# A change to a kernel

A Trainium2 kernel in raw Bass. Each change is traced through the code before it is run; then its result is given, and at the end why.

## The inputs

From the reference program:

~~~python
D_MODEL = 1024
BATCH = 1
SEQ = 512
DEPTH = 1
GRID_W = 64
CTX_LEN = 256
N_MIXERS = 4
EPS = 1e-6
N_MOD = 6
FNET_GROUPS = 4
FNET_GROUP_DIM = D_MODEL // FNET_GROUPS
NA_HEADS = 16
NA_HEAD_DIM = D_MODEL // NA_HEADS
NA_WIN_ROWS = 8
NA_WIN_COLS = 16
SG_CHUNK = 128
SG_GROUPS = 4
SG_DIM = D_MODEL
SG_GROUP_DIM = SG_DIM // SG_GROUPS
ATT_HEADS = 16
ATT_KV_HEADS = 4
ATT_GROUP = ATT_HEADS // ATT_KV_HEADS
ATT_HEAD_DIM = D_MODEL // ATT_HEADS
ATT_Q_BLOCK = 128
ROPE_THETA = 10000.0
FFN_DIM = 2816
FFN_CONV = 3
MIX_WIDTH = D_MODEL
RWKV_WIDTH = MIX_WIDTH // 2
POOL_WIDTH = MIX_WIDTH - RWKV_WIDTH
HEAD_SIZE = 64
N_HEADS = RWKV_WIDTH // HEAD_SIZE
D_DECAY_LORA = max(32, int(round(1.8 * RWKV_WIDTH ** 0.5 / 32)) * 32)
D_AAA_LORA = max(32, int(round(1.8 * RWKV_WIDTH ** 0.5 / 32)) * 32)
D_GATE_LORA = max(32, int(round(0.6 * RWKV_WIDTH ** 0.8 / 32)) * 32)
POOL_WINDOWS = (2, 4, 8, 16)
N_POOL_GROUPS = len(POOL_WINDOWS)
RWKV_COLS = sum(SPLIT_SIZES[:6])
def setup_inputs(seed=0):
    out = dict(first_inputs(seed))
    for name, value in second_inputs(seed + 1).items():
        if name != "x":
            out[name + "_2"] = value
    return out
def setup_inputs(seed=0):
    import zlib
    import numpy as np
    out = dict(_drawn_inputs(seed))
    spreads = {}
    factors = {'b_mod': 4.217,
     'g_norm_mix': 8.0,
     'g_norm_ffn': 7.515,
     'b_ffn_conv': 38.191,
     'w_lora_up_2': 7.835,
     'a0_2': 4.908,
     'ln_b_2': 8.0,
     'k_k_2': 3.08}
    for name, (base, spread) in spreads.items():
        noise = np.random.default_rng([zlib.crc32(name.encode()), seed]).standard_normal(out[name].shape)
        drawn = base * np.exp(spread * noise) if base else spread * noise
        out[name] = jnp.asarray(drawn.astype(out[name].dtype))
    for name, factor in factors.items():
        out[name] = (out[name] * factor).astype(out[name].dtype)
    return out
~~~

## The kernel

This version passes the check below. Parts that the changes do not touch are left out, as marked.

~~~python
from contextlib import ExitStack
import numpy as np
import concourse.bass as bass
from concourse import mybir
P = 128
T = 512
D = 1024
KT = D // P
F = 2816
FT = F // P
TT_ = T // P
FG = 256
NCOS = T // 2 + 2
NSIN = T // 2
NF = NCOS + NSIN
RW = 512
HS = 64
PAIRS = RW // P
CH = 64
NCH = T // CH
NCP = NCH // 2
EPS = 1e-6
GN_EPS = 64e-5
L2_EPS = 1e-12
KAPPA = float(np.exp(-0.5))
WINDOWS = (2, 4, 8, 16)
PADW = 16
LEVELS = (1, 2, 4, 8, 16, 32)
IN_STARTS_RW = [1536, 1600] + [s + P * p for p in range(PAIRS) for s in (512, 0, 1024)]
IN_STARTS = IN_STARTS_RW + [1696 + P * g for g in range(len(WINDOWS))]
U_DFT = 0
U_FNET = 1
U_UP0 = U_FNET + KT
# ... lines 34 to 36 left out
U_IN = U_DN1 + FT
U_OUT = U_IN + len(IN_STARTS)
U_UP2 = U_OUT + KT
U_DN2 = U_UP2 + 2 * FT
NU = U_DN2 + FT
RING = 4
AHEAD = 3
VEC = {}
NVEC = 0
# ... lines 46 to 51 left out
NCONST = 3 * P + len(WINDOWS) * PADW
NMASK = 4 * P + len(LEVELS) * P + P
INVERT = range(2, len(LEVELS) + 1)
LAST = len(LEVELS)
def fnet_bank(m):
    return 6 if m == 0 else (m - 1) % 4
class Buffers:
    def __init__(self, bank, MB, MK, TT, T, U, X, AA, BT, KT, VT, MT, GH, S, RP, y, ysq, OV, sd):
        self.bank, self.MB, self.MK, self.TT, self.T = bank, MB, MK, TT, T
        self.U, self.X, self.AA, self.BT, self.KT, self.VT = U, X, AA, BT, KT, VT
        self.MT, self.GH, self.S, self.RP, self.y, self.ysq, self.OV, self.sd = MT, GH, S, RP, y, ysq, OV, sd
def _per_level(inner, outer):
    return [x.format(n=n) for n in INVERT for x in inner + (outer if n < LAST else [])]
PE_STEPS = (["tA", "tB", "tK", "tV"] + [f"L{i}" for i in range(NCP)] + [f"K{i}" for i in range(NCP)] + ["t1a", "t1b"]
# ... lines 66 to 68 left out
VE_STEPS = (["tB"] + [f"L{i}" for i in range(NCP)] + [f"K{i}" for i in range(NCP)] + ["D1a", "D1b", "t1b"]
# ... lines 70 to 72 left out
AC_STEPS = (["tA", "tK", "tV", "t1a"] + _per_level(["U{n}a", "U{n}b"], ["t{n}a"])
            + ["AV", "GHa", "OV", "sq", "sd", "affine"])
PO_STEPS = [f"X{n}" for n in INVERT]
def at(steps, pair, name):
    return pair // 2 * len(steps) + steps.index(name) + 1
LAG = 14
def in_turns(pair_program, closing):
    def lane(q):
        for p in range(q, PAIRS, 2):
            yield from pair_program(p)
    even, odd, after_even = lane(0), lane(1), closing()
    for _ in range(LAG):
        next(even)
    for _ in even:
        next(odd)
    for _ in odd:
        next(after_even, None)
    for _ in after_even:
        pass
def build(nc, a_vec, a_const, a_mask, a_x, a_xt, a_cs, a_wmod, a_w, a_lora, a_pool, out):
    f32, f32r = mybir.dt.float32, mybir.dt.float32r
    ACT = mybir.ActivationFunctionType
    ALU = mybir.AluOpType
    MUL, ADD, SUB, MAX = ALU.mult, ALU.add, ALU.subtract, ALU.max
    with ExitStack() as ctx:
        lo_edge = (nc.sbuf_base + 63) // 64 * 64
        place = [lo_edge]
        def reserve(n_floats):
            o = place[0]
            place[0] += (4 * n_floats + 31) // 32 * 32
            return o
        def view(name, shape, offset, dt=f32):
            return nc.alloc_sbuf_tensor_at(name, shape, dt, offset=offset)
        def fresh(name, shape, dt=f32):
            return view(name, shape, reserve(int(np.prod(shape[1:]))), dt)
        raw = fresh("raw", [P, RING, D])
        o_whi, o_wlo = reserve(RING * D), reserve(RING * D)
        w_hi = view("w_hi", [P, RING, D], o_whi, f32r)
        w_lo = view("w_lo", [P, RING, D], o_wlo, f32r)
        xT = fresh("xT", [P, KT, T])
        o_act = reserve(2 * KT * T)
        act_hi = view("act_hi", [P, KT, T], o_act, f32r)
        act_lo = view("act_lo", [P, KT, T], o_act + 4 * KT * T, f32r)
        o_hid = reserve(2 * FT * T)
        hid_hi = view("hid_hi", [P, FT * T], o_hid, f32r)
        hid_lo = view("hid_lo", [P, FT * T], o_hid + 4 * FT * T, f32r)
        o_misc = reserve(3 * D)
        o_acc = reserve(D)
        sumsq = fresh("sumsq", [P, T])
        o_rstd = reserve(T)
        rstd = view("rstd", [P, T], o_rstd)
        vec = fresh("vec", [P, NVEC])
        const = fresh("const", [P, NCONST])
# ... lines 126 to 128 left out
        ident, ones, bones = const[:, 0:P], const[:, P:2 * P], const[:, 2 * P:3 * P]
        inv_count = const[:, 3 * P:]
        c_silu, gain, sh_dc = small[:, 0:8], small[:, 8:16], small[:, 16:24]
        x_ss, gain2, one_minus_ka, g_both = small[:, 24:28], small[:, 28:36], small[:, 36:40], small[:, 40:48]
        y_dc = small[:, 48:56]
        def v(name, i=0, n=1):
            return vec[:, VEC[name] + i:VEC[name] + i + n]
        def mod(which, m):
            return mods[:, which * KT + m:which * KT + m + 1]
        SH1, SC1, GT1, SH2, SC2, GT2 = range(6)
# ... lines 139 to 146 left out
        sq_buf = view("sq_buf", [P, KT, T], o_hid)
        sq_mid = view("sq_mid", [P, KT, T], o_hid + 4 * KT * T)
        wm_ring = view("wm_ring", [P, 3, D], o_misc)
        mod_acc = view("mod_acc", [P, D], o_acc)
        junk = view("junk", [P, D], o_hid + 4 * FT * T + 4 * TT_ * (D + NF))
        g_buf = view("g_buf", [P, 2, T], o_misc)
        u_buf = view("u_buf", [P, 2, T], o_misc + 4 * 2 * T)
        t_buf = view("t_buf", [P, 2, T], o_hid + 4 * 8 * T)
        a_buf = view("a_buf", [P, 2, T], o_hid + 4 * 10 * T)
        o_tb = o_misc + 4 * 4 * T
        def tiles(name, first, n=1):
            return view(name, [P, n, T], o_hid + 4 * T * first)
        rAR = view("rAR", [P, 2, PAIRS, T], o_hid)
# ... lines 160 to 175 left out
        def half_set(n, **places):
            def w(name, shape):
                return view(f"{name}{n}", shape, places[name])
            return Buffers(
                MB=w("MB", [P, NCP, 4, P]), MK=w("MK", [P, NCP, 4, P]), TT=w("TT", [P, NCP, 2, P]),
                T=w("T", [P, NCP, 2, P]), U=w("U", [P, NCP, 2, P]), X=w("X", [P, NCP, 2, P]), AA=w("AA", [P, NCP, 2, P]),
                BT=w("BT", [P, T]), KT=w("KT", [P, T]), VT=w("VT", [P, T]),
                MT=w("MT", [P, NCH, P]), GH=w("GH", [P, 2, 2 * NCP, HS]),
                S=view(f"S{n}", [P, NCH, P], places["U"]), RP=view(f"RP{n}", [P, T], places["X"]),
                y=view(f"y{n}", [P, T], places["BT"]), ysq=view(f"ysq{n}", [P, T], places["VT"]),
                OV=view(f"OV{n}", [P, T], places["AA"]), sd=view(f"sd{n}", [P, T], places["AA"] + 4 * T), bank=4 * n)
        t4 = 4 * T
        sets = [half_set(0, MB=o_act, MK=o_act + 4 * t4, MT=o_act + 8 * t4, GH=o_act + 10 * t4, TT=o_hid + 32 * t4, T=o_hid + 34 * t4, U=o_hid + 36 * t4,
                         X=o_hid + 38 * t4, AA=o_hid + 40 * t4, BT=o_act + 12 * t4, KT=o_act + 13 * t4, VT=o_act + 14 * t4),
                half_set(1, MB=o_whi, MK=o_whi + 4 * t4, MT=o_wlo + 2 * t4, GH=o_wlo, TT=o_wlo + 6 * t4, T=o_wlo + 4 * t4, U=o_hid + 42 * t4,
                         X=o_misc, AA=o_misc + 2 * t4, BT=o_misc + 4 * t4, KT=o_act + 15 * t4, VT=o_rstd)]
# ... lines 192 to 195 left out
        ps = ctx.enter_context(nc.psum_tensor("ps", [P, 8, T], f32))
        sems = {}
        def sem(name):
            if name not in sems:
                sems[name] = ctx.enter_context(nc.semaphore(name))
            return sems[name]
        raw_full = [sem(f"raw_full{i}") for i in range(RING)]
        wm_full = [sem(f"wm_full{i}") for i in range(3)]
        hi_done, lo_done = sem("hi_done"), sem("lo_done")
        unit_used = sem("unit_used")
        for n in ("loaded_vec", "loaded_const", "loaded_cs", "loaded_xt", "loaded_lora", "loaded_masks"):
# ... lines 207 to 210 left out
        def step_waits(eng, p):
            def on(sems_, steps):
                return lambda name: eng.wait_ge(sems_[p % 2], at(steps, p, name))
            return on(tensor_step, PE_STEPS), on(vector_step, VE_STEPS), on(scalar_step, AC_STEPS), on(pool_step, PO_STEPS)
        def ffn_sems(s):
            return {n: sem(f"f{s}_{n}") for n in ("gate_read", "act_in", "silu", "val_read", "hid", "hid_hi", "hid_lo", "c1", "c2",
                                                  "down_tile", "x_new", "nx_hi", "nx_sq", "nx_lo", "nx_sum", "stat", "sd", "rstd")}
        @block.sync
        def _(sp):
            sp.dma_start(vec[:, :], a_vec).then_inc(sem("loaded_vec"), 16)
            for t in range(TT_):
                sp.dma_start(x_tok[:, t, :], a_x[t * P:(t + 1) * P, :]).then_inc(sem(f"loaded_x{t}"), 16)
            sp.dma_start(cs_raw[:, :, :], a_cs).then_inc(sem("loaded_cs"), 16)
            sp.dma_start(const[:, :], a_const).then_inc(sem("loaded_const"), 16)
            def load_unit(u, slot, turn):
                sp.dma_start(raw[:, slot, :], a_w[u]).then_inc(raw_full[slot], 16)
            def load_wm(i):
                if i >= 3:
                    sp.wait_ge(sem("wm_used"), i - 2)
                sp.dma_start(wm_ring[:, i % 3, :], a_wmod[i]).then_inc(wm_full[i % 3], 16)
            u = 0
            for i in range(6 * KT):
                load_wm(i)
                if i == 3:
                    sp.dma_start(xT[:, :, :], a_xt).then_inc(sem("loaded_xt"), 16)
                if i in (10, 16, 17, 18) or (i > 19 and i % 3 == 0):
                    if u >= RING:
                        sp.wait_ge(lo_done, u - RING + 1)
                    load_unit(u, u % RING, 0)
                    u += 1
            def load_through(first, last):
                n = first
                while n % RING and n < last:
                    sp.wait_ge(lo_done, n - RING + 1)
                    load_unit(n, n % RING, 0)
                    n += 1
                turns = (last - n) // RING
                if turns > 1:
                    with sp.Fori(0, turns) as i:
                        for j in range(RING):
                            sp.wait_ge(lo_done, i * RING + (n + j - RING + 1))
                            sp.dma_start(raw[:, j, :], a_w[bass.ds(i * RING + (n + j), 1)].rearrange("a p n -> p (a n)")).then_inc(raw_full[j], 16)
                    n += turns * RING
                while n < last:
                    sp.wait_ge(lo_done, n - RING + 1)
                    load_unit(n, n % RING, 0)
                    n += 1
            load_through(u, U_UP0 + 8)
            sp.wait_ge(sem("mod_mm"), 6)
            sp.dma_start(lora[:, :, :], a_lora[:, 0:2, :]).then_inc(sem("loaded_lora"), 16)
            sp.dma_start(g_lora[:, :], a_lora[:, 2, :]).then_inc(sem("loaded_lora"), 16)
            sp.dma_start(w_pool[:, :, :], a_pool).then_inc(sem("loaded_lora"), 16)
            load_through(U_UP0 + 8, U_OUT + 2)
            sp.wait_ge(sem("za_read"), PAIRS)
            sp.wait_ge(ffn_sems(1)["stat"], 1)
            sp.dma_start(mask4[:, :], a_mask[:, 0:4 * P]).then_inc(sem("loaded_masks"), 16)
            sp.dma_start(mask_lv[:, :, :], a_mask[:, 4 * P:].rearrange("p (l t) -> p l t", t=P)).then_inc(sem("loaded_masks"), 16)
            load_through(U_OUT + 2, NU)
            for m in range(KT):
                sp.wait_ge(sem("y_out"), m + 1)
                sp.dma_start(out[m * P:(m + 1) * P, :], act_out[:, m, :]).then_inc(sem("stored"), 16)
            sp.wait_ge(sem("stored"), 16 * KT)
        @block.gpsimd
        def _(pool):
            def low(u, slot):
                pool.wait_ge(hi_done, u + 1)
                nc.gpsimd.tensor_tensor(w_lo[:, slot, :], raw[:, slot, :], w_hi[:, slot, :].bitcast(f32), SUB).then_inc(lo_done, 1)
            def low_through(first, last):
                assert first % RING == 0
                with pool.Fori(0, (last - first) // RING) as i:
                    for j in range(RING):
                        low(i * RING + (first + j), j)
                for u in range(first + (last - first) // RING * RING, last):
                    low(u, u % RING)
# ... lines 285 to 287 left out
                def step(ins):
                    n_chain[0] += 1
                    ins.then_inc(sem("pool_chain"), 1)
                    pool.wait_ge(sem("pool_chain"), n_chain[0])
# ... lines 292 to 317 left out
                def did(name, ins):
                    n_step[p % 2] += 1
                    assert at(PO_STEPS, p, name) == n_step[p % 2]
                    ins.then_inc(pool_step[p % 2], 1)
                yield
                yield
                def joining(n):
                    if n == 2:
                        ve_did(f"L{NCP - 1}")
                    else:
                        pe_did(f"U{n - 1}b")
                    for c in range(NCP):
                        ins = nc.gpsimd.tensor_tensor(b.X[:, c, :, :], b.MB[:, c, 0:2, :], mask_lv[:, n - 1:n, :].to_broadcast([P, 2, P]), MUL)
                        if c < NCP - 1:
                            n_chain[0] += 1
                            ins.then_inc(sem("pool_chain"), 1)
                    did(f"X{n}", ins)
# ... lines 335 to 346 left out
            def closing():
                nonlocal u_next
                for name in ("GHb", "Nb", f"S{NCH - 2}", f"S{NCH - 2}"):
                    yield
                    pool.wait_ge(tensor_step[1], at(PE_STEPS, PAIRS - 1, name))
                    low(u_next, u_next % RING)
                    u_next += 1
# ... lines 354 to 360 left out
        def _(act):
            def after(s, n):
                act.wait_ge(s, n)
            def high(u, slot, turn, first=False):
                act.wait_ge(raw_full[slot], 16 * (turn + 1))
                if not first:
                    act.wait_ge(unit_used, u - RING + 1)
                nc.scalar.activation(w_hi[:, slot, :], raw[:, slot, :], ACT.Copy).then_inc(hi_done, 1)
            def high_n(u):
                if u < NU:
                    high(u, u % RING, u // RING, u < RING)
            n_chain = [0]
            def chain(ins):
                n_chain[0] += 1
                ins.then_inc(a_chain, 1)
                act.wait_ge(a_chain, n_chain[0])
# ... lines 377 to 390 left out
                after(sem("seq_mm"), m + 1)
# ... lines 392 to 401 left out
                after(sem("chan_mm"), t + 1)
# ... lines 403 to 405 left out
            def squares(s_new, s_sq, m, dst, ready=None):
                after(s_new, m + 1)
                if ready is not None:
                    after(*ready)
                nc.scalar.activation(dst, xT[:, m, :], ACT.Square).then_inc(s_sq, 1)
            for m in range(KT):
                high_n(U_FNET + m + AHEAD)
                squares(sem("x0_new"), sem("x0_sq"), m, sumsq[:, :] if m == 0 else sq_buf[:, m, :])
            def root(s_stat, s_sd):
                after(s_stat, 1)
                nc.scalar.activation(rstd[:, :], ps[:, 6, :], ACT.Sqrt, bias=v("eps"), scale=1.0 / D).then_inc(s_sd, 1)
            root(sem("x0_stat"), sem("x0_sd"))
            for m in range(KT):
# ... lines 419 to 423 left out
                nc.scalar.activation(act_hi[:, m, :], a_buf[:, m % 2, :], ACT.Copy).then_inc(sem("a_hi"), 1)
            def ffn(stage, u_up, u_dn):
                s = ffn_sems(stage)
                def up_pair(i, first):
                    for q in range(2):
                        j = 2 * i + q
                        for h in range(2):
                            off = u_up + 2 * q + h + AHEAD
                            high(4 * i + off, off % RING, i + off // RING)
                        if stage == 0:
                            act.wait_ge(unit_used, u_up + 2 * j + 1)
                            if not first:
                                act.wait_ge(s["hid_lo"], j - 1)
                            nc.scalar.activation(g_buf[:, q, :], ps[:, 2 * q, :], ACT.Identity, bias=b_conv(j), scale=tap(1, j)).then_inc(s["c1"], 1)
                        act.wait_ge(s["act_in"], j + 1)
                        nc.scalar.activation(g_buf[:, q, :], g_buf[:, q, :], ACT.Silu).then_inc(s["silu"], 1)
                        act.wait_ge(s["hid"], j + 1)
                        nc.scalar.activation(hid_hi[:, bass.ds(j * T, T)], g_buf[:, q, :], ACT.Copy).then_inc(s["hid_hi"], 1)
                up_pair(0, True)
                with act.Fori(1, FT // 2) as i:
                    up_pair(i, False)
                for kt in range(FT):
                    high_n(u_dn + kt + AHEAD)
            def b_conv(j):
                return vec[:, bass.ds(VEC["b_conv"] + j, 1)]
            def tap(k, j):
                return vec[:, bass.ds(VEC["conv"] + k * FT + j, 1)]
            def next_input(s, m, g):
                after(s["x_new"], m + 1)
                nc.scalar.activation(act_hi[:, m, :], xT[:, m, :], ACT.Copy, scale=v(g, m)).then_inc(s["nx_hi"], 1)
                nc.scalar.activation(sumsq[:, :] if m == 0 else sq_buf[:, m, :], xT[:, m, :], ACT.Square).then_inc(s["nx_sq"], 1)
            after(sem("wm_used"), 6 * KT)
            ffn(0, U_UP0, U_DN0)
            s0 = ffn_sems(0)
            after(sem("g_both"), 1)
            for m in range(KT):
                after(s0["x_new"], m + 1)
                nc.scalar.activation(act_hi[:, m, :], xT[:, m, :], ACT.Copy, scale=g_both[:, m:m + 1]).then_inc(s0["nx_hi"], 1)
                nc.scalar.activation(sumsq[:, :] if m == 0 else sq_buf[:, m, :], xT[:, m, :], ACT.Square).then_inc(s0["nx_sq"], 1)
                nc.scalar.activation(sq_mid[:, m, :], xT[:, m, :], ACT.Square, scale=v("g_mid", m)).then_inc(s0["nx_sq"], 1)
            after(s0["stat"], 1)
            nc.scalar.activation(sumsq[:, :], ps[:, 6, :], ACT.Sqrt, bias=v("eps"), scale=1.0 / D).then_inc(s0["sd"], 1)
            after(sem("mid_ms"), 1)
            nc.scalar.activation(rstd[:, :], rstd[:, :], ACT.Sqrt).then_inc(sem("mid_sd"), 1)
            ffn(1, U_UP1, U_DN1)
            s1 = ffn_sems(1)
# ... lines 470 to 502 left out
                def did(name, ins):
                    n_step[p % 2] += 1
                    assert at(AC_STEPS, p, name) == n_step[p % 2], name
                    ins.then_inc(scalar_step[p % 2], 1)
                def copy(name, dst, bank, *pattern, **sizes):
                    pe_did(name)
                    src = ps[:, b.bank + bank, :]
                    did(name, nc.scalar.activation(dst, src.rearrange(*pattern, **sizes) if pattern else src, ACT.Copy))
                def squares_out(name, dst, half, bank):
                    copy(name, dst[:, slice(0, 2) if half == "a" else slice(2, 4), :, :], bank, "q (c h t) -> q c h t", c=2, h=2)
# ... lines 513 to 546 left out
            def mix_hi(p):
                nc.scalar.activation(act_hi[:, p, :], rG[:, p, :], ACT.Copy).then_inc(sem("mix_hi"), 1)
            def pool_hi(g):
                after(sem("pool_mm"), g + 1)
                nc.scalar.activation(act_hi[:, PAIRS + g, :], ps[:, g, :], ACT.Copy, scale=v("pool_scale", g)).then_inc(sem("pool_hi"), 1)
# ... lines 552 to 586 left out
        def _(ve):
            after = ve.wait_ge
            count = {}
            def chain(ins, name=None):
                s = v_chain if name is None else sem(name)
                count[name] = count.get(name, 0) + 1
                ins.then_inc(s, 1)
                ve.wait_ge(s, count[name])
            def tt(o, a, b, op, name=None):
                chain(nc.vector.tensor_tensor(o, a, b, op), name)
            def stt(o, a, s, b, op0, op1, name=None):
                chain(nc.vector.scalar_tensor_tensor(o, a, s, b, op0, op1), name)
            def tsc(o, a, s1, s2, op0, op1, name=None):
                chain(nc.vector.tensor_scalar(o, a, s1, s2, op0, op1), name)
            after(sem("x_sd"), 1)
# ... lines 602 to 607 left out
            after(sem("c_silu"), 1)
            def wm(i):
                vv, k = divmod(i, KT)
                after(wm_full[i % 3], 16 * (i // 3 + 1))
                if k == 0:
                    if vv:
                        after(sem("mod_mm"), vv)
                    tsc(mod_acc[:, :], wm_ring[:, i % 3, :], c_silu[:, 0:1], None, MUL, ALU.bypass, "wm_used")
                else:
                    stt(mod_acc[:, :], wm_ring[:, i % 3, :], c_silu[:, k:k + 1], mod_acc[:, :], MUL, ADD, "wm_used")
            def mod_out(vv):
                after(sem("mod_mm"), vv + 1)
                tt(mods[:, vv * KT:(vv + 1) * KT], ps[:, 7, vv * KT:(vv + 1) * KT], v("b_mod", vv * KT, KT), ADD, "mod_read")
            for vv in (SH1, SC1):
                for k in range(KT):
                    wm(vv * KT + k)
                mod_out(vv)
            stt(gain, mods[:, SC1 * KT:(SC1 + 1) * KT], 1.0, v("g_mix", 0, KT), ADD, MUL)
            tsc(sh_dc, mods[:, SH1 * KT:(SH1 + 1) * KT], float(T), None, MUL, ALU.bypass)
            after(sem("y_raw"), 2 * KT)
# ... lines 628 to 634 left out
            def f_low(t):
                after(sem("f_hi"), t + 1)
                tt(act_lo[:, t, :], f_buf[:, t % 2, :], act_hi[:, t, :].bitcast(f32), SUB, "f_lo")
# ... lines 638 to 664 left out
            def inverse(s_sd, name):
                after(s_sd, 1)
                ve.wait_ge(s_sd, 1)
                chain(nc.vector.reciprocal(rstd[:, :], rstd[:, :]), name)
            inverse(sem("x0_sd"), "x0_rstd")
            def a_low(m):
                after(sem("a_hi"), m + 1)
                tt(act_lo[:, m, :], a_buf[:, m % 2, :], act_hi[:, m, :].bitcast(f32), SUB, "a_lo")
# ... lines 673 to 676 left out
                if m:
                    a_low(m - 1)
            a_low(KT - 1)
            for k in range(KT):
                wm(GT2 * KT + k)
            def ffn(stage, u_up):
                s = ffn_sems(stage)
                def tap(k, j):
                    return vec[:, bass.ds(VEC["conv"] + k * FT + j, 1)]
                def up_pair(i, first):
                    for q in range(2):
                        j = 2 * i + q
                        gate, val, g, u_ = ps[:, 2 * q, :], ps[:, 2 * q + 1, :], g_buf[:, q, :], u_buf[:, q, :]
                        if stage == 0:
                            ve.wait_ge(s["c1"], j + 1)
                            nc.vector.scalar_tensor_tensor(g[:, 1:T], gate[:, 0:T - 1], tap(0, j), g[:, 1:T], MUL, ADD).then_inc(s["c2"], 1)
                            ve.wait_ge(s["c2"], j + 1)
                            nc.vector.scalar_tensor_tensor(g[:, 0:T - 1], gate[:, 1:T], tap(2, j), g[:, 0:T - 1], MUL, ADD).then_inc(s["act_in"], 1)
                            ve.wait_ge(s["silu"], j + 1)
                            ve.wait_ge(unit_used, u_up + 2 * j + 2)
                            nc.vector.tensor_tensor(g, val, g, MUL).then_inc(s["hid"], 1)
                        else:
                            ve.wait_ge(unit_used, u_up + 2 * j + 1)
                            if not first:
                                ve.wait_ge(s["hid_lo"], j - 1)
                            nc.vector.tensor_tensor(g, gate, rstd[:, :], MUL).then_inc(s["act_in"], 1)
                            ve.wait_ge(unit_used, u_up + 2 * j + 2)
                            nc.vector.tensor_tensor(u_, val, rstd[:, :], MUL).then_inc(s["val_read"], 1)
                            ve.wait_ge(s["silu"], j + 1)
                            ve.wait_ge(s["val_read"], j + 1)
                            nc.vector.tensor_tensor(g, g, u_, MUL).then_inc(s["hid"], 1)
                        ve.wait_ge(s["hid_hi"], j + 1)
                        nc.vector.tensor_tensor(hid_lo[:, bass.ds(j * T, T)], g, hid_hi[:, bass.ds(j * T, T)].bitcast(f32), SUB).then_inc(s["hid_lo"], 1)
                up_pair(0, True)
                if stage == 0:
                    mod_out(GT2)
                if stage == 1:
                    ve.wait_ge(ffn_sems(0)["sd"], 1)
                    chain(nc.vector.reciprocal(sumsq[:, :], sumsq[:, :]))
                    for m in range(KT):
                        stt(xT[:, m, :], xT[:, m, :], v("g_mid", m), sumsq[:, :], MUL, MUL)
                with ve.Fori(1, FT // 2) as i:
                    up_pair(i, False)
                ve.wait_ge(s["hid_lo"], FT)
            def next_x(stage, scale, g):
                s, f = ffn_sems(stage), f"f{stage}_"
                gains = g_both if stage == 0 else None if g is None else v(g, 0, KT)
                def low(m):
                    after(s["nx_hi"], m + 1)
                    stt(act_lo[:, m, :], xT[:, m, :], gains[:, m:m + 1], act_hi[:, m, :].bitcast(f32), MUL, SUB, f + "nx_lo")
                for m in range(KT):
                    after(s["down_tile"], m + 1)
                    stt(xT[:, m, :], ps[:, m, :], mod(GT2, m) if scale is None else scale, xT[:, m, :], MUL, ADD, f + "x_new")
                    if gains is not None and m:
                        low(m - 1)
                if gains is not None:
                    low(KT - 1)
                if stage == 0:
                    for m in range(1, KT):
                        after(s["nx_sq"], 2 * m + 1)
                        tt(sumsq[:, :], sumsq[:, :], sq_buf[:, m, :], ADD, f + "nx_sum")
                    for m in range(1, KT):
                        after(s["nx_sq"], 2 * m + 2)
                        tt(sq_mid[:, 0, :], sq_mid[:, 0, :], sq_mid[:, m, :], ADD, "mid_sum")
                    after(s["sd"], 1)
                    tsc(rstd[:, :], ps[:, 6, :], EPS / D, EPS * EPS, MUL, ADD)
                    after(sem("mid_stat"), 1)
                    stt(rstd[:, :], ps[:, 7, :], 1.0 / D, rstd[:, :], MUL, ADD, "mid_ms")
                    after(sem("mid_sd"), 1)
                    chain(nc.vector.reciprocal(rstd[:, :], rstd[:, :]), f + "rstd")
                    return
                for m in range(1, KT):
                    after(s["nx_sq"], m + 1)
                    tt(sumsq[:, :], sumsq[:, :], sq_buf[:, m, :], ADD, f + "nx_sum")
                inverse(s["sd"], f + "rstd")
# ... lines 752 to 760 left out
            def shifted(i, dst):
                after(unit_used, U_IN + i + 1)
                pad = pads[:, i % 2, :]
                tt(pad[:, 1:T + 1], ps[:, i % 4, :], rstd[:, :], MUL)
                tt(diff[:, :], pad[:, 0:T], pad[:, 1:T + 1], SUB)
                stt(dst, diff[:, :], v("mu", i), pad[:, 1:T + 1], MUL, ADD, "in_read")
# ... lines 767 to 803 left out
                def did(name, ins):
                    n_step[p % 2] += 1
                    assert at(VE_STEPS, p, name) == n_step[p % 2], name
                    ins.then_inc(vector_step[p % 2], 1)
                def bank(k, n=1):
                    return ps[:, b.bank + k, :]
                def bank4(k):
                    return bank(k).rearrange("q (c h t) -> q c h t", c=2, h=2)
# ... lines 812 to 883 left out
            def mix_lo(p):
                after(sem("mix_hi"), p + 1)
                tt(act_lo[:, p, :], rG[:, p, :], act_hi[:, p, :].bitcast(f32), SUB, "mix_lo")
            def pool_lo(g):
                after(sem("pool_hi"), g + 1)
                stt(act_lo[:, PAIRS + g, :], ps[:, g, :], v("pool_scale", g), act_hi[:, PAIRS + g, :].bitcast(f32), MUL, SUB, "pool_lo")
            def closing():
# ... lines 891 to 899 left out
                yield
                ve.wait_ge(tensor_step[1], at(PE_STEPS, PAIRS - 1, "Nb"))
                pool_lo(3)
            in_turns(pair, closing)
# ... lines 904 to 919 left out
        def _(pe):
            after = pe.wait_ge
            def three(o, wh, wl, xh, xl, start, stop):
                nc.tensor.matmul(o, wh, xh, start=start, stop=False)
                nc.tensor.matmul(o, wh, xl, start=False, stop=False)
                return nc.tensor.matmul(o, wl, xh, start=False, stop=stop)
            def blk(slot, b):
                return w_hi[:, slot, b * P:(b + 1) * P], w_lo[:, slot, b * P:(b + 1) * P]
            def mod_columns(vv):
                after(sem("wm_used"), KT * (vv + 1))
                for m in range(KT):
                    last = nc.tensor.matmul(ps[:, 7, vv * KT + m:vv * KT + m + 1], mod_acc[:, m * P:(m + 1) * P], ones[:, 0:1], start=True, stop=True)
                last.then_inc(sem("mod_mm"), 1)
            after(sem("cs_lo"), 1)
            for m in range(KT):
# ... lines 935 to 937 left out
                for bank, c0, n in ((b, 0, NCOS), (b + 1, NCOS, NSIN)):
                    for k in range(TT_):
                        after(sem("xn_lo"), k + 1)
                        w = slice(k * D + m * P, k * D + (m + 1) * P)
                        x = slice(k * NF + c0, k * NF + c0 + n)
                        last = three(ps[:, bank, 0:n], xn_hi[:, w], xn_lo[:, w], cs_hi[:, x], cs_lo[:, x], k == 0, k == TT_ - 1)
                last.then_inc(sem("seq_mm"), 1)
            after(sem("loaded_const"), 16)
            mod_columns(SH1)
            mod_columns(SC1)
            after(lo_done, U_DFT + 1)
            for t in range(KT):
# ... lines 950 to 954 left out
                for f, c0, n in ((0, 0, NCOS), (1, NCOS, NSIN)):
                    for kk in range(2):
                        x = slice((2 * g + kk) * NF + c0, (2 * g + kk) * NF + c0 + n)
                        last = three(ps[:, b + f, 0:n], *blk(0, 4 * f + 2 * kk + mm), y_hi[:, x], y_lo[:, x], kk == 0, kk == 1)
                last.then_inc(sem("chan_mm"), 1)
            after(sem("chan_mm"), KT)
            pe.sem_inc(unit_used, 1)
            def unit_by_output(u, slot, bank, ready=None):
                after(lo_done, u + 1)
                for k in range(KT):
                    if ready is not None:
                        after(ready, k + 1)
                    last = three(ps[:, bank, :], *blk(slot, k), act_hi[:, k, :], act_lo[:, k, :], k == 0, k == KT - 1)
                last.then_inc(unit_used, 1)
            for m in range(KT):
                if m >= 4:
                    after(sem("x0_new"), m - 3)
                unit_by_output(U_FNET + m, (U_FNET + m) % RING, fnet_bank(m), sem("f_lo") if m == 0 else None)
                if m == 2:
                    mod_columns(GT1)
                if m == 5:
                    mod_columns(SH2)
            mod_columns(SC2)
            def stat(s_sum, n, s_stat, bank=6, sums=sumsq[:, :]):
                after(s_sum, n)
                nc.tensor.matmul(ps[:, bank, :], ones, sums, start=True, stop=True).then_inc(s_stat, 1)
            stat(sem("x0_sum"), KT - 1, sem("x0_stat"))
            def ffn(stage, u_up, u_dn, ready, mid):
                s = ffn_sems(stage)
                def up_pair(i, first):
                    for q in range(2):
                        j = 2 * i + q
                        for h in range(2):
                            off = u_up + 2 * q + h
                            if not first:
                                if stage == 0:
                                    pe.wait_ge(s["act_in"] if h == 0 else s["hid"], j - 1)
                                else:
                                    pe.wait_ge(s["act_in"] if h == 0 else s["val_read"], j - 1)
                            unit_by_output(4 * i + off, off % RING, 2 * q + h, ready if first and q == 0 and h == 0 else None)
                        if first and q == 0:
                            mid()
                up_pair(0, True)
                with pe.Fori(1, FT // 2) as i:
                    up_pair(i, False)
                def down(kt, u, slot, x, start, stop, signal=True):
                    after(lo_done, u + 1)
                    after(s["hid_lo"], kt + 1)
                    for m in range(KT):
                        last = three(ps[:, m, :], *blk(slot, m), hid_hi[:, x], hid_lo[:, x], start, stop)
                    last.then_inc(unit_used, 1)
                after(lo_done, u_dn + 1)
                for m in (4, 5, 6, 7, 0, 1, 2, 3):
                    if m == 0:
                        after(s["hid"], FT)
                    last = three(ps[:, m, :], *blk(u_dn % RING, m), hid_hi[:, 0:T], hid_lo[:, 0:T], True, False)
                last.then_inc(unit_used, 1)
                for kt in range(1, 4):
                    down(kt, u_dn + kt, (u_dn + kt) % RING, slice(kt * T, (kt + 1) * T), False, False)
                with pe.Fori(1, (FT - 2) // 4) as i:
                    for j in range(4):
                        down(4 * i + j, 4 * i + (u_dn + j), (u_dn + j) % RING, bass.ds((4 * i + j) * T, T), False, False)
                after(lo_done, u_dn + FT)
                after(s["hid_lo"], FT)
                for m in range(KT):
                    for kt in (FT - 2, FT - 1):
                        x = slice(kt * T, (kt + 1) * T)
                        last = three(ps[:, m, :], *blk((u_dn + kt) % RING, m), hid_hi[:, x], hid_lo[:, x], False, kt == FT - 1)
                    last.then_inc(s["down_tile"], 1)
                after(s["down_tile"], KT)
                pe.sem_inc(unit_used, 2)
            ffn(0, U_UP0, U_DN0, sem("a_lo"), lambda: mod_columns(GT2))
            s0, s1, s2 = (ffn_sems(i) for i in range(3))
            def mid_stats():
                after(s0["x_new"], KT)
                stat(s0["nx_sum"], KT - 1, s0["stat"])
                stat(sem("mid_sum"), KT - 1, sem("mid_stat"), 7, sq_mid[:, 0, :])
# ... lines 1032 to 1070 left out
                def did(name, ins):
                    n_step[p % 2] += 1
                    assert at(PE_STEPS, p, name) == n_step[p % 2], name
                    ins.then_inc(tensor_step[p % 2], 1)
                def bank(k):
                    return ps[:, b.bank + k, :]
# ... lines 1077 to 1100 left out
                def systems(half):
                    c0 = 0 if half == "a" else 2
                    return [(c, h, slice(((c - c0) * 2 + h) * P, ((c - c0) * 2 + h + 1) * P)) for c in (c0, c0 + 1) for h in range(2)]
                def flip(n, k0):
                    for k, half in enumerate("ab"):
                        ve_did(f"D{n}{half}")
                        for c, h, o in systems(half):
                            last = nc.tensor.transpose(bank(k0 + k)[:, o], b.TT[:, c, h, :], ident)
                        did(f"t{n}{half}", last)
# ... lines 1110 to 1227 left out
def _columns(a):
    return np.asarray(a).reshape(-1, P).T
def _by_output(w):
    return w.reshape(KT, P, -1, P).transpose(2, 1, 0, 3).reshape(-1, P, D)
# ... lines 1232 to 1250 left out
def kernel(**inputs):
# ... lines 1252 to 1265 left out
    def gated(a, b):
        return np.stack([_by_output(a), _by_output(b)], 1).reshape(-1, P, D)
# ... lines 1268 to 1286 left out
    args = [nc.dram_tensor(k, a.shape, mybir.dt.from_np(a.dtype), kind="ExternalInput").ap() for k, a in arrays.items()]
    result = nc.dram_tensor("result", (D, T), mybir.dt.float32, kind="ExternalOutput").ap()
# ... lines 1289 to 1292 left out
~~~

## The check

Each version is built for the chip and then run in the instruction-level simulator with its race detector on. The run must end, and the outputs must be finite and agree with the reference within bounds. A version can fail by a data race, a semaphore race, a deadlock, NaN or inf, wrong values, a read of memory that it has not written, or a refusal by the build. The simulator fills memory that was never written with NaN and refuses most reads of bytes that still belong to an earlier tile.

## Change 1, to the kernel above

~~~diff
--- before.py
+++ after.py
@@ -54,7 +54,17 @@
 INVERT = range(2, len(LEVELS) + 1)
 LAST = len(LEVELS)
 def fnet_bank(m):
-    return 6 if m == 0 else (m - 1) % 4
+    return (m + 6) % 7
+def wm_places():
+    last, turns, res = {}, {}, []
+    for i in range(6 * KT):
+        n = i % 7 if i < 2 * KT else (i - 2 * KT) % 7 if i < 5 * KT else 11 + i % 4
+        if n > 2 and 2 * KT <= i < 5 * KT:
+            n += 4
+        turns[n] = turns.get(n, 0) + 1
+        res.append((n, turns[n], last.get(n)))
+        last[n] = i
+    return res
 class Buffers:
     def __init__(self, bank, MB, MK, TT, T, U, X, AA, BT, KT, VT, MT, GH, S, RP, y, ysq, OV, sd):
         self.bank, self.MB, self.MK, self.TT, self.T = bank, MB, MK, TT, T
@@ -109,7 +119,8 @@
         o_whi, o_wlo = reserve(RING * D), reserve(RING * D)
         w_hi = view("w_hi", [P, RING, D], o_whi, f32r)
         w_lo = view("w_lo", [P, RING, D], o_wlo, f32r)
-        xT = fresh("xT", [P, KT, T])
+        o_x = reserve(KT * T)
+        xT = view("xT", [P, KT, T], o_x)
         o_act = reserve(2 * KT * T)
         act_hi = view("act_hi", [P, KT, T], o_act, f32r)
         act_lo = view("act_lo", [P, KT, T], o_act + 4 * KT * T, f32r)
@@ -118,8 +129,9 @@
         hid_lo = view("hid_lo", [P, FT * T], o_hid + 4 * FT * T, f32r)
         o_misc = reserve(3 * D)
         o_acc = reserve(D)
-        sumsq = fresh("sumsq", [P, T])
-        o_rstd = reserve(T)
+        o_sums = reserve(2 * T)
+        sumsq = view("sumsq", [P, T], o_sums)
+        o_rstd = o_sums + 4 * T
         rstd = view("rstd", [P, T], o_rstd)
         vec = fresh("vec", [P, NVEC])
         const = fresh("const", [P, NCONST])
@@ -147,7 +159,11 @@
         sq_buf = view("sq_buf", [P, KT, T], o_hid)
         sq_mid = view("sq_mid", [P, KT, T], o_hid + 4 * KT * T)
         wm_ring = view("wm_ring", [P, 3, D], o_misc)
+        wm_early = view("wm_early", [P, 4, D], o_x)
+        wm_mid = view("wm_mid", [P, 4, D], o_hid + 4 * FT * T)
+        wm_late = view("wm_late", [P, 4, D], o_hid + 4 * (FT * T - 4 * D))
         mod_acc = view("mod_acc", [P, D], o_acc)
+        mod_acc2 = view("mod_acc2", [P, D], o_sums)
         junk = view("junk", [P, D], o_hid + 4 * FT * T + 4 * TT_ * (D + NF))
         g_buf = view("g_buf", [P, 2, T], o_misc)
         u_buf = view("u_buf", [P, 2, T], o_misc + 4 * 2 * T)
@@ -200,7 +216,13 @@
                 sems[name] = ctx.enter_context(nc.semaphore(name))
             return sems[name]
         raw_full = [sem(f"raw_full{i}") for i in range(RING)]
-        wm_full = [sem(f"wm_full{i}") for i in range(3)]
+        wm_full = [sem(f"wm_full{i}") for i in range(15)]
+        wm_place = wm_places()
+        def wm_buf(n):
+            tensor, first = ((wm_ring, 0), (wm_early, 3), (wm_mid, 7), (wm_late, 11))[0 if n < 3 else (n + 1) // 4]
+            return tensor[:, n - first, :]
+        def acc_of(vv):
+            return mod_acc2[:, :] if vv == SC1 else mod_acc[:, :]
         hi_done, lo_done = sem("hi_done"), sem("lo_done")
         unit_used = sem("unit_used")
         for n in ("loaded_vec", "loaded_const", "loaded_cs", "loaded_xt", "loaded_lora", "loaded_masks"):
@@ -213,8 +235,10 @@
                 return lambda name: eng.wait_ge(sems_[p % 2], at(steps, p, name))
             return on(tensor_step, PE_STEPS), on(vector_step, VE_STEPS), on(scalar_step, AC_STEPS), on(pool_step, PO_STEPS)
         def ffn_sems(s):
-            return {n: sem(f"f{s}_{n}") for n in ("gate_read", "act_in", "silu", "val_read", "hid", "hid_hi", "hid_lo", "c1", "c2",
-                                                  "down_tile", "x_new", "nx_hi", "nx_sq", "nx_lo", "nx_sum", "stat", "sd", "rstd")}
+            names = ["act_in", "silu", "hid", "hid_hi", "hid_lo", "down_tile", "x_new", "nx_sq", "nx_sum", "stat", "sd", "rstd"]
+            names += ["c1", "c2"] if s == 0 else ["val_read"]
+            names += ["nx_hi", "nx_lo"] if s < 2 else []
+            return {n: sem(f"f{s}_{n}") for n in names}
         @block.sync
         def _(sp):
             sp.dma_start(vec[:, :], a_vec).then_inc(sem("loaded_vec"), 16)
@@ -225,17 +249,26 @@
             def load_unit(u, slot, turn):
                 sp.dma_start(raw[:, slot, :], a_w[u]).then_inc(raw_full[slot], 16)
             def load_wm(i):
-                if i >= 3:
-                    sp.wait_ge(sem("wm_used"), i - 2)
-                sp.dma_start(wm_ring[:, i % 3, :], a_wmod[i]).then_inc(wm_full[i % 3], 16)
-            u = 0
-            for i in range(6 * KT):
+                n, _, before = wm_place[i]
+                if before is not None:
+                    sp.wait_ge(sem("wm_used"), before + 1)
+                sp.dma_start(wm_buf(n), a_wmod[i]).then_inc(wm_full[n], 16)
+            for i in range(2 * KT):
                 load_wm(i)
-                if i == 3:
+            load_unit(0, 0, 0)
+            u = 1
+            for i in range(2 * KT, 5 * KT):
+                if i == 2 * KT + 3:
+                    sp.wait_ge(sem("seq_mm"), KT)
+                load_wm(i)
+                if i == 2 * KT + 6:
+                    sp.wait_ge(sem("wm_used"), 2 * KT)
                     sp.dma_start(xT[:, :, :], a_xt).then_inc(sem("loaded_xt"), 16)
-                if i in (10, 16, 17, 18) or (i > 19 and i % 3 == 0):
-                    if u >= RING:
-                        sp.wait_ge(lo_done, u - RING + 1)
+                    while u < RING:
+                        load_unit(u, u % RING, 0)
+                        u += 1
+                if i > 2 * KT + 6 and (i - 2 * KT) % 3 == 1:
+                    sp.wait_ge(lo_done, u - RING + 1)
                     load_unit(u, u % RING, 0)
                     u += 1
             def load_through(first, last):
@@ -255,12 +288,18 @@
                     sp.wait_ge(lo_done, n - RING + 1)
                     load_unit(n, n % RING, 0)
                     n += 1
-            load_through(u, U_UP0 + 8)
+            sp.wait_ge(sem("chan_mm"), KT)
+            for i in range(5 * KT, 5 * KT + 4):
+                load_wm(i)
+            load_through(u, U_UP0 + 7)
+            for i in range(5 * KT + 4, 6 * KT):
+                load_wm(i)
+            load_through(U_UP0 + 7, U_UP0 + 20)
             sp.wait_ge(sem("mod_mm"), 6)
             sp.dma_start(lora[:, :, :], a_lora[:, 0:2, :]).then_inc(sem("loaded_lora"), 16)
             sp.dma_start(g_lora[:, :], a_lora[:, 2, :]).then_inc(sem("loaded_lora"), 16)
             sp.dma_start(w_pool[:, :, :], a_pool).then_inc(sem("loaded_lora"), 16)
-            load_through(U_UP0 + 8, U_OUT + 2)
+            load_through(U_UP0 + 20, U_OUT + 2)
             sp.wait_ge(sem("za_read"), PAIRS)
             sp.wait_ge(ffn_sems(1)["stat"], 1)
             sp.dma_start(mask4[:, :], a_mask[:, 0:4 * P]).then_inc(sem("loaded_masks"), 16)
@@ -452,7 +491,7 @@
                 after(s["x_new"], m + 1)
                 nc.scalar.activation(act_hi[:, m, :], xT[:, m, :], ACT.Copy, scale=v(g, m)).then_inc(s["nx_hi"], 1)
                 nc.scalar.activation(sumsq[:, :] if m == 0 else sq_buf[:, m, :], xT[:, m, :], ACT.Square).then_inc(s["nx_sq"], 1)
-            after(sem("wm_used"), 6 * KT)
+            after(sem("wm_used"), 5 * KT)
             ffn(0, U_UP0, U_DN0)
             s0 = ffn_sems(0)
             after(sem("g_both"), 1)
@@ -608,19 +647,22 @@
             after(sem("c_silu"), 1)
             def wm(i):
                 vv, k = divmod(i, KT)
-                after(wm_full[i % 3], 16 * (i // 3 + 1))
+                n, turn, _ = wm_place[i]
+                acc = acc_of(vv)
+                after(wm_full[n], 16 * turn)
                 if k == 0:
-                    if vv:
+                    if vv > SC1:
                         after(sem("mod_mm"), vv)
-                    tsc(mod_acc[:, :], wm_ring[:, i % 3, :], c_silu[:, 0:1], None, MUL, ALU.bypass, "wm_used")
+                    tsc(acc, wm_buf(n), c_silu[:, 0:1], None, MUL, ALU.bypass, "wm_used")
                 else:
-                    stt(mod_acc[:, :], wm_ring[:, i % 3, :], c_silu[:, k:k + 1], mod_acc[:, :], MUL, ADD, "wm_used")
+                    stt(acc, wm_buf(n), c_silu[:, k:k + 1], acc, MUL, ADD, "wm_used")
             def mod_out(vv):
                 after(sem("mod_mm"), vv + 1)
                 tt(mods[:, vv * KT:(vv + 1) * KT], ps[:, 7, vv * KT:(vv + 1) * KT], v("b_mod", vv * KT, KT), ADD, "mod_read")
             for vv in (SH1, SC1):
                 for k in range(KT):
                     wm(vv * KT + k)
+            for vv in (SH1, SC1):
                 mod_out(vv)
             stt(gain, mods[:, SC1 * KT:(SC1 + 1) * KT], 1.0, v("g_mix", 0, KT), ADD, MUL)
             tsc(sh_dc, mods[:, SH1 * KT:(SH1 + 1) * KT], float(T), None, MUL, ALU.bypass)
@@ -677,8 +719,6 @@
                 if m:
                     a_low(m - 1)
             a_low(KT - 1)
-            for k in range(KT):
-                wm(GT2 * KT + k)
             def ffn(stage, u_up):
                 s = ffn_sems(stage)
                 def tap(k, j):
@@ -709,13 +749,17 @@
                         nc.vector.tensor_tensor(hid_lo[:, bass.ds(j * T, T)], g, hid_hi[:, bass.ds(j * T, T)].bitcast(f32), SUB).then_inc(s["hid_lo"], 1)
                 up_pair(0, True)
                 if stage == 0:
+                    for i in range(1, 4):
+                        for k in range(3 * i - 3, min(3 * i, KT)):
+                            wm(GT2 * KT + k)
+                        up_pair(i, False)
                     mod_out(GT2)
                 if stage == 1:
                     ve.wait_ge(ffn_sems(0)["sd"], 1)
                     chain(nc.vector.reciprocal(sumsq[:, :], sumsq[:, :]))
                     for m in range(KT):
                         stt(xT[:, m, :], xT[:, m, :], v("g_mid", m), sumsq[:, :], MUL, MUL)
-                with ve.Fori(1, FT // 2) as i:
+                with ve.Fori(4 if stage == 0 else 1, FT // 2) as i:
                     up_pair(i, False)
                 ve.wait_ge(s["hid_lo"], FT)
             def next_x(stage, scale, g):
@@ -928,7 +972,7 @@
             def mod_columns(vv):
                 after(sem("wm_used"), KT * (vv + 1))
                 for m in range(KT):
-                    last = nc.tensor.matmul(ps[:, 7, vv * KT + m:vv * KT + m + 1], mod_acc[:, m * P:(m + 1) * P], ones[:, 0:1], start=True, stop=True)
+                    last = nc.tensor.matmul(ps[:, 7, vv * KT + m:vv * KT + m + 1], acc_of(vv)[:, m * P:(m + 1) * P], ones[:, 0:1], start=True, stop=True)
                 last.then_inc(sem("mod_mm"), 1)
             after(sem("cs_lo"), 1)
             for m in range(KT):
@@ -942,8 +986,9 @@
                         x = slice(k * NF + c0, k * NF + c0 + n)
                         last = three(ps[:, bank, 0:n], xn_hi[:, w], xn_lo[:, w], cs_hi[:, x], cs_lo[:, x], k == 0, k == TT_ - 1)
                 last.then_inc(sem("seq_mm"), 1)
-            after(sem("loaded_const"), 16)
-            mod_columns(SH1)
+                if m == KT // 2:
+                    after(sem("loaded_const"), 16)
+                    mod_columns(SH1)
             mod_columns(SC1)
             after(lo_done, U_DFT + 1)
             for t in range(KT):
@@ -967,8 +1012,8 @@
                     last = three(ps[:, bank, :], *blk(slot, k), act_hi[:, k, :], act_lo[:, k, :], k == 0, k == KT - 1)
                 last.then_inc(unit_used, 1)
             for m in range(KT):
-                if m >= 4:
-                    after(sem("x0_new"), m - 3)
+                if m == KT - 1:
+                    after(sem("x0_new"), 1)
                 unit_by_output(U_FNET + m, (U_FNET + m) % RING, fnet_bank(m), sem("f_lo") if m == 0 else None)
                 if m == 2:
                     mod_columns(GT1)
@@ -992,10 +1037,14 @@
                                 else:
                                     pe.wait_ge(s["act_in"] if h == 0 else s["val_read"], j - 1)
                             unit_by_output(4 * i + off, off % RING, 2 * q + h, ready if first and q == 0 and h == 0 else None)
-                        if first and q == 0:
+                        if first and q == 0 and stage > 0:
                             mid()
                 up_pair(0, True)
-                with pe.Fori(1, FT // 2) as i:
+                if stage == 0:
+                    for i in range(1, 4):
+                        up_pair(i, False)
+                    mid()
+                with pe.Fori(4 if stage == 0 else 1, FT // 2) as i:
                     up_pair(i, False)
                 def down(kt, u, slot, x, start, stop, signal=True):
                     after(lo_done, u + 1)
~~~

### Trace

1. The diff in order.
   - `fnet_bank` becomes (m+6)%7, and `wm_places` maps 48 modulation loads to 15 places.
   - `xT` and `sumsq` get named offsets, and `o_rstd` becomes `o_sums + 4 * T`. Views `wm_early`, `wm_mid`, `wm_late` and `mod_acc2` are added. `wm_full` grows to 15.
   - `ffn_sems` drops names per stage.
   - SP: loads 0..15, then 16..39 mixed with units, then 40..43, units through U_UP0+6, loads 44..47, then more units.
   - Act: waits `wm_used` for 5*KT before ffn(0).
   - Vector: `wm` takes its place and accumulator from tables. Both early `mod_out` calls follow both early accumulations. GT2 accumulation moves between up pairs.
   - PE: `mod_columns(SH1)` moves inside the sequence loop, the fnet loop waits only at m=7, and GT2 columns come after pair 3.

2. fnet banks: m=0..7 gives 6,0,1,2,3,4,5,6. Can m=1 overwrite a chan result still being read? At m=0 the ready loop reaches `f_lo` >= 8, after every f value was produced and split. Bank 6 is reused at m=7 behind `x0_new` >= 1. Stat on bank 6 waits `x0_sum` >= 7, after all x updates. Banks are closed.

3. Places.
   - i=0..15 gives 0..6,0..6,0,1.
   - i=16..22 gives 0,1,2,7,8,9,10, and this repeats to i=39.
   - i=40..47 gives 11,12,13,14,11,12,13,14.
   - `wm_buf` tuple indexes: n=3..6 gives 1, 7..10 gives 2, 11..14 gives 3, all within bounds.
   - Each place has its own semaphore, and a reload waits `before + 1`, so a place has one load in flight.

4. Overlays.
   - `wm_early` covers 8T floats of `xT`. Its last users are loads 10..13. The xT load waits `wm_used` >= 16, so it follows them.
   - `wm_mid` is the first 8T of the hid_lo area, filled after `seq_mm` >= 8. The aliases placed there are in left-out lines.
   - `wm_late` covers 14T..22T of the hid_hi area, after `chan_mm` >= 8. Stage 0 writes hid_hi only at j=0..7 before the last wm, below 14T. The place of `f_buf` is left out.
   - `mod_acc2` needs 1024 floats, exactly sumsq plus rstd. `sumsq` is next written after `x0_new`, which follows the vector wait on `mod_mm` >= 2. The wm for GT1 waits `mod_mm` >= 2 before reusing `mod_acc`.

5. Bank 7 early. Vector now runs all 16 wm, then `mod_out(SH1)`, which reads bank 7 columns 0..7 after `mod_mm` >= 1. PE's `mod_columns(SC1)` waits `wm_used` >= 16, and that increment now precedes the read. Before the change, `mod_out(SH1)` stood ahead of the SC1 wm calls, so `wm_used` covered the read. No printed wait now orders PE's write of columns 8..15 against this read. The bytes are disjoint but the bank is shared, and the Trainium skill's PSUM page says simultaneous access to a bank and quadrant by two engines is a collision even at disjoint columns. Whether the two coincide depends on timing: after SH1, PE still has sequence groups m=5,6,7 to run. This is a possible race.

6. Early SP order. Could SP stop at `seq_mm` >= 8 before units 1..3 while Act needs unit 1? Formerly unit 1 was issued after load 16, which waited `wm_used` >= 14. That needed SC1 wm calls, hence `mod_mm` >= 1, hence all sequence groups. Act therefore could not need unit 1 before the sequence groups finished. Unit 0 now needs only `wm_used` >= 9. Units 4..9 are issued at i=23,26,29,32,35,38 behind lo_done 1..6. Formerly those waits stood at i=21,24,...,36, so no load is held earlier. No cycle arises here.

7. Late SP order. U_UP0 = U_FNET + KT = 9. After the loop u=10. `load_through(u, U_UP0 + 7)` has last=16: it loads 10 and 11, turns is (16-12)//4 = 1, not above 1, so the last while loads 12..15. Unit 16 is not issued. SP then runs:
   - load 44: before=40, waits `wm_used` >= 41.
   - load 45: waits 42.
   - load 46: waits 43.
   - load 47: place 14, before=43, waits `wm_used` >= 44.
   Only after load 47 comes `load_through(U_UP0 + 7, U_UP0 + 20)`, which first issues unit 16.

8. Who makes `wm_used` 44? The vector stage 0 code has `for k in range(3 * i - 3, min(3 * i, KT))` and then `up_pair(i, False)`.
   - After up_pair(0), i=1 runs k=0,1,2, loads 40,41,42, bringing `wm_used` to 43. Then up_pair(1) runs.
   - i=2 runs k=3, load 43, giving 44.
   So 44 needs the whole of vector up_pair(1) first.

9. What does up_pair(1) need?
   - Vector at j=2 waits `c1` >= 3. At j=3 it waits `unit_used` >= u_up + 2*3 + 2 = 17, so unit 16 must be finished.
   - Act at i=1, q=0, h=0 has off = 9+0+0+3 = 12 and calls high(4+12 = 16, slot 0, turn 1+3 = 4). It waits `raw_full[0]` >= 80, the fifth load of slot 0: units 0,4,8,12,16. Only four have been issued, so the value stays 64.
   - That wait stands ahead of Act's `c1` for j=2. Unit 17 is needed next, and 18 and 19 at q=1, all behind the same SP wait.
   - Pool's low of unit 16 waits `hi_done` >= 17, and PE's unit 16 waits `lo_done` >= 17.

10. Can another issuer or increment break this? Units are loaded only by SP, whose program is printed in full. `wm_used` is counted by vector wm calls, and PE's waits of KT*(vv+1) fit exactly eight per modulation. The GT2 wm calls are the printed ones, since the former block before ffn is removed. Act's earlier highs reach unit 8+3 = 11 in fnet, then 12..15 in pair 0, so pair 0 completes and the machine does reach this point. The cycle is SP on `wm_used` 44, vector on `c1` 3, Act on `raw_full[0]` 80, and the SP load behind its own wait.

11. Remaining places.
   - PE pairs 1..3 unrolled use act_in/hid waits j-1, as the loop does, and the loops from 4 cover pairs 4..10.
   - GT2 columns wait `wm_used` >= 48, reached before vector pair 3. PE issues them after pair 3, and vector reads after pair 3, so that order is sound by itself.
   - The dropped `ffn_sems` names: stage 0 uses c1, c2, nx_hi, nx_lo; stage 1 uses val_read, nx_hi, nx_lo. The printed uses are present.

12. Weighing. The bank 7 overlap is earlier but depends on timing and touches disjoint columns. The cycle in steps 7 to 10 holds on every schedule, because each wait needs a count that cannot arrive. The forecast is a hang in the first pairs of the first feed-forward stage, with SP stopped before load 47.

Verdict before the run: it deadlocks (chance of passing: 4 in 100).

### Result

The version failed with a data race.

~~~text
PsumBankConflict: PSUM bank conflict (core 0): DVE READ(ps) and the earlier PE WRITE(ps) both use PSUM bank 7, partitions 0-31, and nothing orders them: the earlier instruction is PE instruction #201 and engine DVE is only synchronized with PE instructions through #128.
Prior Instruction I-3860 :  PE Matmult wait:S[wm_used]>=16 out=[dt.float32@ps_set+3592:[[4096, 128], [1, 1]]] in=[dt.float32@const_60_set+128:[[448, 128], [1, 1]], dt.float32@mod_acc2_75_set:[[1024, 128], [1, 128]]] start_tensor_calc=True stop_tensor_calc=True tile_size=(128, 128) tile_position=(0, 0) 
Current Instruction I-1879 : DVE TensorTensor wait:S[mod_mm]>=1 out=[dt.float32@mods_61_set:[[48, 128], [1, 8]]] in=[dt.float32@ps_set+3584:[[4096, 128], [1, 8]], dt.float32@vec_59_set+8:[[248, 128], [1, 8]]] op=AluOpType.add  update:S[mod_read]++1
~~~

## Trying a fix

Step 5: DVE I-1879, `mod_out(SH1)`, waits only `mod_mm` >= 1, while PE #201, I-3860, opens `mod_columns(SC1)` in bank 7. PE #128 ends SH1. Waiting for `mod_mm` >= 2 orders both. The cycle of steps 7 to 10 lies behind it and is mended too.

~~~diff
--- before.py
+++ after.py
@@ -292,8 +292,8 @@
             for i in range(5 * KT, 5 * KT + 4):
                 load_wm(i)
-            load_through(u, U_UP0 + 7)
+            load_through(u, U_UP0 + 11)
             for i in range(5 * KT + 4, 6 * KT):
                 load_wm(i)
-            load_through(U_UP0 + 7, U_UP0 + 20)
+            load_through(U_UP0 + 11, U_UP0 + 20)
             sp.wait_ge(sem("mod_mm"), 6)
             sp.dma_start(lora[:, :, :], a_lora[:, 0:2, :]).then_inc(sem("loaded_lora"), 16)
@@ -663,4 +663,5 @@
                 for k in range(KT):
                     wm(vv * KT + k)
+            after(sem("mod_mm"), 2)
             for vv in (SH1, SC1):
                 mod_out(vv)
~~~

Both reads of bank 7 now follow both PE writes, and no wait in a circle appears, since `mod_out(SC1)` needed 2 anyway. Units 16 to 19 now precede loads 44 to 47, so pair 1 finishes and load 43 brings `wm_used` to 44 without unit 20. Unit 19 needs only `lo_done` 16. The main risk left is `wm_late` or `wm_mid` over buffers whose lines are left out. Chance of passing: 77 in 100.

The patched version passed the check.

The pass confirms that the bank 7 conflict is gone and that the patched version runs to the end; it was not run on a chip. No run tested either hunk alone, so the hang rests on the count. The wait cures the conflict. The SH1 read now waits for the SC1 columns too, and loads 44..47 now queue behind units 16..19. A `mod_read` wait in `mod_columns` before the SC1 matmuls would also do.

## Why change 1 failed

The rule is in the Trainium skill's PSUM page: two engines on one bank and quadrant must be ordered, disjoint columns included. In the kernel before the change, `mod_out(SH1)` and its chained wait stood before the SC1 `wm` calls, so `wm_used` >= 16 implied that the read had finished. The same page says that a collision on trn2 raises an error and mostly returns wrong data to colliding readers; whether these accesses meet on a chip depends on when PE finishes its sequence groups and when vector finishes its sixteenth `wm` (not run).

The second fault, by the count, is one of queue order: SP issues in program order, so a load that waits for a consumer must not stand ahead of a unit which that consumer needs first.

The trace in hindsight. Step 5 found the exact pair and the lost edge, but closed with "This is a possible race", and step 12 put it below the hang because it "depends on timing and touches disjoint columns". The checker asks only for an ordering edge, and none exists on any schedule. The code also stands earlier in the program than the feed-forward stage.

The hang of steps 7 to 10 holds on a recount, though the failing run ended before it and no run shows it. The patched version does not have it: `load_through(u, U_UP0 + 11)` issues units 16..19 before loads 44..47.

Step 4 says that j=0..7 are written before the last `wm`. The last `wm` calls precede `up_pair(3)`, so only j=0..5 are. Its conclusion about space below 14T stands.

To carry over. When a change moves a PSUM read behind the work whose semaphore releases another engine's next write to the same bank and quadrant, look for another edge that orders the two, from the read to the write or from the write to the read. If there is none, count the pair as a certain ordering fault even at disjoint columns, and rank it by where it comes in the program.
